# A change to a kernel

A Trainium2 kernel in Tile. Each change is traced through the code before it is run; then its result is given, and at the end why.

## The inputs

From the reference program:

~~~python
D_MODEL = 2048
BATCH = 1
SEQ = 256
DEPTH = 1
HEAD_DIM = 64
N_Q_HEADS = 16
N_KV_HEADS = 2
GQA_GROUP = N_Q_HEADS // N_KV_HEADS
ATTN_WIDTH = N_Q_HEADS * HEAD_DIM
KV_WIDTH = N_KV_HEADS * HEAD_DIM
WINDOW = 128
BLOCK = 128
MIX_WIDTH = D_MODEL
CONV_WIDTH = MIX_WIDTH - ATTN_WIDTH
CONV_GROUP_SIZE = 64
N_CONV_GROUPS = CONV_WIDTH // CONV_GROUP_SIZE
CONV_KERNEL = 31
IN_WIDTH = ATTN_WIDTH + 2 * KV_WIDTH + 2 * CONV_WIDTH
D_FF = 5632
LN_EPS = 1e-5
DEEPNORM_ALPHA = (2.0 * DEPTH) ** 0.25
DEEPNORM_BETA = (8.0 * DEPTH) ** -0.25
ATTN_SCALE = 1.0 / math.sqrt(HEAD_DIM)
kernel_name = "hymba_swa_sink_conformer_conv_macaron_deepnorm"
_drawn_inputs = setup_inputs
def setup_inputs(seed: int = 0) -> dict:
    key = jax.random.key(seed)
    ks = jax.random.split(key, 24)
    L = DEPTH
    nrm = lambda k, shape, s: jax.random.normal(k, shape, jnp.float32) * s
    gain = lambda k, n: 1.0 + nrm(k, (L, n), 0.02)
    return {
        "x": nrm(ks[0], (BATCH, SEQ, D_MODEL), 1.0),
        "ffn1_w_gate": nrm(ks[1], (L, D_MODEL, D_FF), D_MODEL ** -0.5),
        "ffn1_w_up": nrm(ks[2], (L, D_MODEL, D_FF), D_MODEL ** -0.5),
        "ffn1_w_down": nrm(ks[3], (L, D_FF, D_MODEL), D_FF ** -0.5 * DEEPNORM_BETA),
        "ln1_g": gain(ks[4], D_MODEL),
        "ln1_b": nrm(ks[5], (L, D_MODEL), 0.02),
        "w_in": nrm(ks[6], (L, D_MODEL, IN_WIDTH), D_MODEL ** -0.5),
        "b_in": nrm(ks[7], (L, IN_WIDTH), 0.02),
        "attn_sinks": nrm(ks[8], (L, N_Q_HEADS), 0.5),
        "conv_dw_w": nrm(ks[9], (L, CONV_KERNEL, CONV_WIDTH), CONV_KERNEL ** -0.5),
        "conv_dw_b": nrm(ks[10], (L, CONV_WIDTH), 0.02),
        "conv_ln_g": gain(ks[11], CONV_WIDTH),
        "conv_ln_b": nrm(ks[12], (L, CONV_WIDTH), 0.02),
        "w_out": nrm(ks[13], (L, MIX_WIDTH, D_MODEL), MIX_WIDTH ** -0.5 * DEEPNORM_BETA),
        "b_out": nrm(ks[14], (L, D_MODEL), 0.02),
        "ln2_g": gain(ks[15], D_MODEL),
        "ln2_b": nrm(ks[16], (L, D_MODEL), 0.02),
        "ffn2_w_gate": nrm(ks[17], (L, D_MODEL, D_FF), D_MODEL ** -0.5),
        "ffn2_w_up": nrm(ks[18], (L, D_MODEL, D_FF), D_MODEL ** -0.5),
        "ffn2_w_down": nrm(ks[19], (L, D_FF, D_MODEL), D_FF ** -0.5 * DEEPNORM_BETA),
        "ln3_g": gain(ks[20], D_MODEL),
        "ln3_b": nrm(ks[21], (L, D_MODEL), 0.02),
    }
def setup_inputs(seed=0):
    import zlib
    import numpy as np
    out = dict(_drawn_inputs(seed))
    spreads = {}
    factors = {'ln1_g': 2.81,
     'b_in': 6.866,
     'attn_sinks': 48.72,
     'conv_dw_b': 6.252,
     'conv_ln_g': 102.507,
     'conv_ln_b': 102.192,
     'b_out': 29.601,
     'ln2_g': 2.712,
     'ln2_b': 2.874,
     'ln3_g': 23.669,
     'ln3_b': 22.844,
     'ln1_b': 5.714}
    for name, (base, spread) in spreads.items():
        noise = np.random.default_rng([zlib.crc32(name.encode()), seed]).standard_normal(out[name].shape)
        drawn = base * np.exp(spread * noise) if base else spread * noise
        out[name] = __import__('jax').numpy.asarray(drawn.astype(out[name].dtype))
    for name, factor in factors.items():
        out[name] = (out[name] * factor).astype(out[name].dtype)
    return out
~~~

## The kernel

This version passes the check below. Parts that the changes do not touch are left out, as marked.

~~~python
import math
from contextlib import ExitStack
import concourse.bass as bass
import concourse.tile as tile
from concourse import mybir
from concourse._compat import with_exitstack
from concourse.masks import make_identity
F32 = mybir.dt.float32
F32R = mybir.dt.float32r
BF16 = mybir.dt.bfloat16
I32 = mybir.dt.int32
AF = mybir.ActivationFunctionType
ALU = mybir.AluOpType
AX = mybir.AxisListType
PSUM = bass.MemoryType.PSUM
P = 128
D = 2048
S = 256
DFF = 5632
# ... lines 20 to 27 stand in the diff
    ((0, "S"), (2, "C"), (3, "C"), (1, "S"), (4, "C"), (5, "C"), (6, "C"), (7, "C")),
)
SUMMED = (0, 1)
JG = 2
NC_ = D // 512
# ... lines 33 to 39 left out
RSQRT_SEED = float(0x5F3759DF)
RAW_BUFS = 4
RING = 8
LEAD = 7
# ... lines 44 to 50 stand in the diff
ORDER = "ccqqccqqccqqcc"
CAP = 1.6
FILL = 4.0
CONV_AT = (1, 3, 1)
# ... lines 55 to 59 left out
ZB = 5
LN_AT = (
    {0: "z0 z1 z2 z3", 5: "t0 t1 | s0 s1", 6: "l t2 t3 | s2", 7: "l | s3", 8: "l", 9: "l"},
    {0: "z0 z1", 1: "l", 2: "l z2 z3", 3: "w", 6: "t0 t1 | s0", 7: "l t2 t3 | s1", 8: "l | s2", 9: "l | s3", 10: "l"},
)
ATT = ((1, 1, 3, 3, 6, 8, 9), (1, 2, 4, 4, 6, 8, 9))
# ... lines 66 to 71 stand in the diff
        self.xT, self.x_raw, self.xcat = xT, x_raw, xcat
        self.loaded = self.open = self.whole = self.done = self.used = self.now = 0
        self.jobs, self.ready, self.pending, self.sets = [], {}, [], 0
        self.later, self.background, self.backlog = [], None, 0.0
        self.paced, self.soon = False, []
        self.x_left, self.begun, self.places, self.make_places = KT // 2, 0, None, None
        self.most = len(sources)
        n = KT // 2
        self.order = [g * n + t for t in range(TURNS) for g in range(2)]
        self.order += [g * n + t for g in range(2) for t in range(TURNS, n)]
    def get_x(self, k0, nk):
        k = slice(k0, k0 + nk)
        src = self.xT[k0 // 2].rearrange("p (k n) -> p k n", k=2)
        self.nc.sync.dma_start(self.x_raw[:, k], src)
        self.jobs.append((None, self.x_raw[:, k], self.xcat[:, k]))
    def get(self, raw, n, at, width):
        src = self.sources[n][:, at : at + width] if n >= 4 else self.head[n, at // 512]
        self.nc.sync.dma_start(raw[:, at : at + width], src)
        self.jobs.append((n, raw[:, at : at + width], at))
# ... lines 91 to 95 left out
    def placed(self):
        if self.places is None and self.make_places is not None:
            self.places = self.make_places()
        return self.places is not None
    def load(self):
        while self.open < RAW_BUFS and self.loaded < len(self.sources):
            n = self.loaded
            if isinstance(self.sources[n], tuple):
# ... lines 104 to 106 left out
                continue
            if n < 4:
# ... lines 109 to 114 left out
                continue
            raw = self.raw()
            if n < len(self.order) and self.order[n] < KT // 2:
                self.get_x(2 * self.order[n], 2)
            self.get(raw, n, 0, 1024)
            self.jobs.append(("free", None, None))
    def load_set(self, n):
        k = 2 * (self.begun % 2)
        raws = [self.places[:, k], self.places[:, k + 1]]
        self.begun += 1
        self.sets += 1
        self.loaded += 4
        for raw, src in zip(raws, self.sources[n][0]):
            self.nc.sync.dma_start(raw, src)
        for i, work in enumerate((self.zeroth, self.first, self.second, self.third)):
            self.jobs.append((n + i, raws, work))
    def upper(self, n, raw):
        pair = [self.pool.tile([P, 1024], F32R, tag=t, name=f"{t}{n}", bufs=RING) for t in ("hi", "lo")]
        raw = raw if isinstance(raw, list) else [raw]
        w = raw[0].shape[1]
        parts = [[x_, *(t[:, i * w : (i + 1) * w] for t in pair)] for i, x_ in enumerate(raw)]
        for x_, hi, lo in parts:
            self.nc.scalar.copy(hi, x_)
        def lower():
            for x_, hi, lo in parts:
                self.nc.vector.tensor_tensor(out=lo, in0=x_, in1=hi.bitcast(F32), op=ALU.subtract)
            self.vector(1.14 if len(raw) * w == 1024 else 0.6)
            self.ready[n] = pair
# ... lines 143 to 152 left out
    def zeroth(self, n, raws):
        zero = self.upper(n, raws[0])
        self.flush()
        raws.append(zero)
    def first(self, n, raws):
        a, b = ([r[:, :512], r[:, 512:]] for r in raws[:2])
        t = [self.act.tile([P, 512], F32, tag="bc", name=f"sum{n}", bufs=BC) for _ in range(2)]
        raws.append(t)
# ... lines 161 to 178 left out
    def split(self):
# ... lines 180 to 182 left out
        n, raw, at = self.jobs.pop(0)
# ... lines 184 to 199 left out
        else:
# ... lines 201 to 204 left out
            cols = slice(at, at + raw.shape[1])
# ... lines 206 to 218 left out
    def ahead(self, most):
        while most > 0 and self.jobs:
            n = self.jobs[0][0]
            if n is not None and n >= min(self.used + LEAD, self.done + RING, self.most):
# ... lines 223 to 226 left out
    def can(self):
        n = self.jobs[0][0] if self.jobs else None
        return bool(self.jobs) and (n is None or n < min(self.used + LEAD, self.done + RING, self.most))
    def pace(self, us, ending=False):
        self.tensor(us)
        while self.backlog < AHEAD and not ending:
            more = self.can() or self.pending
            if self.soon and (not more or self.whole - self.used >= STOCK):
# ... lines 235 to 255 left out
    def until(self, n=None):
        self.most = len(self.sources) if n is None else self.used + n
    def at(self, delay, work, after=False):
        self.later.append((self.now + delay, after, work))
# ... lines 260 to 263 left out
    def tick(self, us):
        self.tensor(us)
        if self.background is not None:
            self.background()
    def step(self, us=2.6):
        self.now += 1
        self.tensor(us)
        for after in (False, True):
# ... lines 272 to 278 left out
        if self.background is not None:
# ... lines 280 to 284 left out
):
# ... lines 286 to 291 left out
    psA = ctx.enter_context(tc.tile_pool(name="psA", bufs=2, space=PSUM))
    psB, psC = (ctx.enter_context(tc.tile_pool(name=n, bufs=2, space=PSUM)) for n in ("psB", "psC"))
    xcat = act.tile([P, KT, 2, S], F32R, tag="xcat", name="xcat0")
    sources = []
    def add_set(kind, both):
        sources.extend(both if kind == "C" else [(both, n) for n in range(4)])
    def down_order(n):
        half = n // 2
        order = [(c, t) for c in range(NC_) for t in range(half)]
        if n <= NT:
            return order
        return sorted(order, key=lambda x_: (x_[0] // 2, x_[0] < 2 and x_[1] >= half - 2, x_[0], x_[1]))
    def add_ffn(wu, wd, plain):
        for (j0, j1), kinds in zip(PARTS, KINDS):
            for g in range(j0 // JG, j1 // JG, 2):
                if g < plain:
                    sources.extend(wu[g + i, q, h] for i in range(2) for q in range(4) for h in range(2))
# ... lines 309 to 318 stand in the diff
    first = len(sources)
    sources.extend(win[i, h] for i in range(26) for h in range(2))
    for half in (0, 1):
        for c in range(NC_):
            sources.extend(wout[c, 2 * half + g, h] for g in range(2) for h in range(2))
    second = len(sources)
# ... lines 325 to 329 left out
    def new_tokens():
        return act.tile([P, 2, D], F32, tag="xt", name="xt", bufs=1)
    xts = [new_tokens()]
    st = Steps(nc, wpool, sources, head, pooled, xT, xts[0].rearrange("p b (k n) -> p (b k) n", n=S), xcat)
# ... lines 334 to 336 left out
    idle = psA.tile([P, 2, 512], F32, tag="gu", name="idle")
    for _ in range(WARM):
# ... lines 339 to 363 left out
    keep = ctx.enter_context(tc.tile_pool(name="keep", bufs=1, space=bass.MemoryType.DRAM))
    sides = [keep.tile([2, P, D], F32, tag=f"y{n}", name=f"y{n}", bufs=1) for n in range(2)]
    def keep_tokens():
        for n in range(2 * NC_):
            b, cols = n // NC_, slice(n % NC_ * 512, (n % NC_ + 1) * 512)
            def one(b=b, cols=cols):
                t = act.tile([P, 512], F32, tag="bc", name="some", bufs=BC)
                nc.gpsimd.dma_start(t, x[b * P : (b + 1) * P, cols])
                def two():
                    nc.scalar.mul(t, t, ALPHA)
# ... lines 374 to 386 stand in the diff
        return t
    waiting = []
    def settle():
        if waiting:
            waiting.pop(0)()
    def evacuate(ps, b, c, factor, stats, stay=False, at=0):
        width = ps.shape[1]
        x_ = xts[0][:, b, c * 512 + at : c * 512 + at + width]
        y = ps if stay else x_
        nc.vector.scalar_tensor_tensor(out=y, in0=ps, scalar=factor, in1=x_, op0=ALU.mult, op1=ALU.add)
        st.vector(0.66, 0.3)
        if stats is not None:
            settle()
            w = 512 * NC_ // stats[b].shape[1]
            for g in range(0, width, w):
                nc.vector.bn_stats(out=stats[b][:, (512 * c + at + g) // w, :], in_=y[:, g : g + w])
    def new_stats(name, parts=1):
        tiles = [small.tile([P, NC_ * (1 + b), 6], F32, tag=f"st{b}", name=f"{name}{b}", bufs=1) for b in range(2)]
        return [t[:, : NC_ * (parts if b else 1)] for b, t in enumerate(tiles)]
    def rsqrt(var, y, between=()):
# ... lines 407 to 415 left out
        for _ in range(3):
# ... lines 417 to 420 left out
    def norm_to_features(b, stats, par, gcol, xc):
        mv, r = par[:, b, 0:2], par[:, b, 2:3]
        behind = BEHIND if gcol > 0 else SKEW
        zs, tps = {}, []
        def turn(c):
            if c % 2 == 0:
                tps.append(psA.tile([P, 2, 4, P], F32, tag="gu", name=f"tp{b}_{c}"))
            tp = tps[c // 2][:, c % 2]
            for k in range(4):
                nc.tensor.transpose(tp[:, k], zs[c][:, k * P : (k + 1) * P], ident)
        def scale(c):
            tp = tps[c // 2][:, c % 2]
            k4, cols = slice(4 * c, 4 * c + 4), slice(b * P, (b + 1) * P)
            full = zs[c].rearrange("p (k n) -> p k n", k=4)
            for k in range(4):
                g, be = (lnp[:, gcol + n, 4 * c + k : 4 * c + k + 1] for n in range(2))
                nc.scalar.activation(full[:, k], tp[:, k], AF.Identity, scale=g, bias=be)
            nc.scalar.copy(xc[:, k4, 0, cols], full)
            waiting.append(lambda: nc.vector.tensor_tensor(
                out=xc[:, k4, 1, cols], in0=full, in1=xc[:, k4, 0, cols].bitcast(F32), op=ALU.subtract
            ))
        def centre(c):
            zs[c] = act.tile([P, 512], F32, tag="z", name=f"z{b}_{c}", bufs=ZB)
            nc.vector.scalar_tensor_tensor(
                out=zs[c], in0=xts[0][:, b, c * 512 : (c + 1) * 512], scalar=mv[:, 0:1],
                in1=rp.to_broadcast([P, 512]), op0=ALU.subtract, op1=ALU.mult,
            )
        parts = {"z": centre, "t": turn, "s": scale, "l": lambda c: settle(), "w": lambda c: st.until()}
        if b == 0:
            st.until(behind)
        nc.vector.bn_aggr(out=mv, in_=stats[b].rearrange("p c s -> p (c s)"))
# ... lines 452 to 454 left out
        for at, plan in LN_AT[b].items():
            at += behind - SKEW if b == 1 and at >= SKEW else 0
            for late, names in enumerate(plan.split("|")):
                for name in names.split():
                    work = lambda part=parts[name[0]], c=int(name[1:] or 0): part(c)
                    work() if at == 0 else st.at(at, work, late == 1)
    stored = []
    def residuals(par, row, more, eng, start, every):
# ... lines 463 to 472 left out
        for c in range(NC_):
            at = start + 1 + c * every
            def get(c=c, at=at):
                g, be = row_chunk(row, c, f"rg{row}_{c}"), row_chunk(row + 1, c, f"rb{row}_{c}")
                bo = row_chunk(more, c, f"ro{row}_{c}") if more is not None else None
                ys = [xts[0][:, b, c * 512 : (c + 1) * 512] for b in range(2)]
                def on(out, a, b_, op):
                    if eng is nc.vector and op is ALU.add:
                        return lambda: nc.gpsimd.dma_start(out, b_, accum_op=ALU.add)
                    def work():
                        eng.tensor_tensor(out=out, in0=a, in1=b_, op=op)
                        if eng is nc.vector:
                            st.vector(0.6)
                    return (lambda: st.soon.append(work)) if st.paced else work
                work = [lambda: nc.scalar.mul(be, be, ALPHA)]
                if more is not None:
                    work.append(on(be, be, bo, ALU.add))
                for b in range(2):
                    work.append(lambda b=b: nc.scalar.activation(
# ... lines 492 to 494 left out
                if eng is nc.vector:
                    for b in range(2):
                        work.append(lambda b=b: store(b))
                def store(b):
                    nc.gpsimd.dma_start(sides[1][b, :, c * 512 : (c + 1) * 512], ys[b])
                    stored.append((b, c))
                for n, x_ in enumerate(work):
                    st.at(5 + n if more is not None else 3 + n // 3, x_, True)
            st.at(at, get, True)
    def norm_to_rows(b, stats, par, gb, store, kept):
        mv, r = par[:, b, 0:2], par[:, b, 2:3]
        ys = [xts[0][:, b, c * 512 : (c + 1) * 512] for c in range(NC_)]
        ins = [kept.get((b, c), [ys[c]]) for c in range(NC_)]
        nc.vector.bn_aggr(out=mv, in_=stats[b].rearrange("p c s -> p (c s)"))
        def parts(c):
            at = 0
            for y in ins[c]:
                yield y, slice(at, at + y.shape[1])
                at += y.shape[1]
        def scaled(c):
            for y, cols in parts(c):
                nc.vector.scalar_tensor_tensor(
                    out=y, in0=y, scalar=mv[:, 0:1], in1=gb[c][0][:, cols], op0=ALU.subtract, op1=ALU.mult
                )
        def last(c):
            for y, cols in parts(c):
                nc.vector.scalar_tensor_tensor(
                    out=ys[c][:, cols], in0=y, scalar=r, in1=gb[c][1][:, cols], op0=ALU.mult, op1=ALU.add
                )
            store(b, c, ys[c], nc.sync)
        if b == 0:
            scaled(0)
            rsqrt(mv[:, 1:2], r, [lambda c=c: scaled(c) for c in range(1, NC_)])
# ... lines 528 to 542 left out
        if b == 0:
            for c in range(NC_):
                last(c)
        else:
            for work, c in ((scaled, 1), (scaled, 2), (last, 1), (last, 2), (scaled, 3)):
                work(c)
            last(3)
            store(b, 0, ys[0], nc.scalar)
    def mm3(ps, s_hi, s_lo, m_hi, m_lo, start, stop):
        nc.tensor.matmul(ps, s_hi, m_hi, start=start, stop=False)
# ... lines 553 to 559 stand in the diff
            x_ = [block(y, k0 + k, b) for y in lhs]
            n = slice(q * 512, (q + 1) * 512)
            mm3(ps, *x_, w[0][:, n], w[1][:, n], k == 0, k == nk - 1)
    def token_mm_part(ps, lhs, t, nk, b, w, low):
        for q in range(2):
            k = 2 * t + q
            at = (slice(None), k, slice(b * P, (b + 1) * P))
            n = slice(q * 512, (q + 1) * 512)
# ... lines 568 to 572 left out
    def token_group(xc, skew):
        lhs = (xc[:, :, 0, :], xc[:, :, 1, :])
        ps = [(psB, psC)[b].tile([P, 512], F32, tag="acc", name=f"grp{b}") for b in range(2)]
        held = []
        for b in range(2 if skew else 0):
            for t in range(skew):
                if b == 0:
                    held.append(st.take())
# ... lines 581 to 585 left out
                if t == skew - 1:
# ... lines 587 to 590 left out
        for t in range(skew, KT // 2):
# ... lines 592 to 597 left out
    def first_groups(xc, done, begun):
        lhs = (xc[:, :, 0, :], xc[:, :, 1, :])
        both = [[p.tile([P, 512], F32, tag="acc", name=f"grp{b}") for b, p in enumerate((psB, psC))]]
        gu = psA.tile([P, 2, 512], F32, tag="gu", name="grp")
        both.append([gu[:, 0], gu[:, 1]])
        n = 0
        while n < len(st.order):
            if n < 2 * TURNS:
                w = [st.take(), st.take()]
                t = st.order[n]
                for q in range(2):
                    for g in range(2):
                        if n + q == 0:
                            begin(both[g], lhs, w[g])
                            continue
                        for b in range(2):
                            k = 2 * t + q
                            at = (slice(None), k, slice(b * P, (b + 1) * P))
                            cols = slice(q * 512, (q + 1) * 512)
                            mm3(both[g][b], lhs[0][at], lhs[1][at], w[g][0][:, cols], w[g][1][:, cols], False, False)
# ... lines 618 to 623 left out
                continue
            g, t = divmod(st.order[n], KT // 2)
            if n == 2 * TURNS:
                begun()
# ... lines 628 to 635 left out
    def begin(ps, lhs, w):
        for i, (x_, y) in enumerate(((0, 0), (1, 0), (0, 1))):
            for b in range(2):
                nc.tensor.matmul(
                    ps[b], lhs[x_][:, 0, b * P : (b + 1) * P], w[y][:, :512], start=i == 0, stop=False
                )
    def tokens_by_pairs(lhs, k0, nk, factor):
        half = nk // 2
        for c in range(NC_):
            sums = [psB.tile([P, 512], F32, tag="acc", name=f"acc{b}") for b in range(2)]
            for t in range(0, half, 2):
                pair = []
                for b in range(2):
                    for n in range(2):
                        if b == 0:
                            pair.append(st.take())
                        token_mm(sums[b], lhs, k0, t + n, nk, b, pair[n])
# ... lines 653 to 655 left out
                            st.tick(1.36)
                    if t == half - 2:
                        evacuate(sums[b], b, c, factor, None)
                    st.step(1.36)
# ... lines 660 to 674 stand in the diff
                    kept[1, c] = [sums[c][1]] if c < NC_ - 1 else halves
            w = st.take()
            token_mm(sums[c][0], lhs, k0, t, nk, 0, w)
# ... lines 678 to 684 stand in the diff
                st.release()
            if t == half - 1 and not held:
                evacuate(sums[c][1], 1, c, factor, stats, kept is not None and c > 0)
            if n == len(order) - 1 and skew:
                finish(0)
            st.step()
        for n, (c, t, w) in enumerate(held):
            if kept is not None and n == skew - 2:
                for h, ps in enumerate(halves):
                    for _, t, w in held[n:]:
                        for q in range(2):
                            k = 2 * t + q
                            x_ = [block(y, k0 + k, 1) for y in lhs]
                            m = slice(q * 512 + h * 256, q * 512 + (h + 1) * 256)
                            mm3(ps, *x_, w[0][:, m], w[1][:, m], k == nk - 4, k == nk - 1)
                    evacuate(ps, 1, c, factor, stats, True, h * 256)
                for _ in range(2):
                    st.release()
                finish(1)
                break
            ends = kept is not None and n == skew - 3
            token_mm(sums[c][1], lhs, k0, t, 2 * t + 2 if ends else nk, 1, w)
            if ends:
                evacuate(sums[c][1], 1, c, factor, None)
            st.release()
            if t == half - 1:
                evacuate(sums[c][1], 1, c, factor, stats, kept is not None and c > 0)
            if n == skew - 1:
                finish(1)
            st.step()
    def by_sums(kinds, blocks, out, shared):
        one, seven = (p.tile([P, 512], F32, tag="acc", name="sum") for p in (psB, psC))
        mid = psA.tile([P, 2, 512], F32, tag="gu", name="sum")
        two, four = (p.tile([P, 512], F32, tag="acc", name="sum") for p in (psB, psC))
        end = psA.tile([P, 2, 512], F32, tag="gu", name="sum")
        bank = {1: one, 7: seven, 5: mid[:, 0], 6: mid[:, 1], 2: two, 4: four, 3: end[:, 0], 0: end[:, 1]}
        final = kinds.rindex("S")
        uses = {k: kinds.count("S") for k in (1, 5, 6, 7)}
        uses |= {k: kinds.count("S") + 2 * kinds.count("C") for k in (2, 3, 4)} | {0: 2 * kinds.count("C")}
        left, ending = dict(uses), [False]
        def product(k, x_, w, half):
            cols = slice(half * 512, (half + 1) * 512)
            left[k] -= 1
            mm3(bank[k], *x_, w[0][:, cols], w[1][:, cols], left[k] == uses[k] - 1, left[k] == 0)
            st.pace(PACE, ending[0])
        for n, kind in enumerate(kinds):
            if kind == "S":
                at = lambda name, n=n: blocks(n, name)
                u = [st.take() for _ in range(2)]
                product(1, at("11"), u[0], 0)
                product(5, at("S1"), u[1], 0)
                product(6, at("S2"), u[1], 1)
                u.append(st.take())
                product(7, at("S3"), u[2], 0)
# ... lines 739 to 742 left out
                u.append(st.take())
                product(4, at("22"), u[3], 0)
                product(3, at("S4"), u[2], 1)
# ... lines 746 to 751 left out
                continue
            for i, (p, q) in enumerate(((2, 4), (3, 0))):
                w = st.take()
                for k, row, at in ((p, "1", (0, i)), (q, "2", (1, i))):
                    ending[0] = n == len(kinds) - 1 and k in (3, 0)
                    for half in range(2):
                        product(k, blocks(n, row + "12"[half]), w, half)
                    if n == len(kinds) - 1 and i == 0:
                        out(at, bank[k])
                if n == len(kinds) - 1 and i == 1:
                    for k, at in ((p, (0, i)), (q, (1, i))):
# ... lines 763 to 778 stand in the diff
                st.vector(0.62, 0.3)
            def shared(bank, tmp=tmp):
                tmp.extend(act.tile([P, 512], F32, tag="z", name="part", bufs=ZB) for k in range(4))
                nc.scalar.mul(tmp[0], bank[1], factor)
                add(tmp[1], bank[6], tmp[0])
# ... lines 784 to 789 stand in the diff
                place = side[1 - at[0], :, (c + at[1]) * 512 : (c + at[1] + 1) * 512]
                if more:
                    nc.gpsimd.dma_start(place, t, accum_op=ALU.add)
# ... lines 793 to 799 stand in the diff
            xs = pool.tile([P, len(SUMMED), 2, 4, P], F32R, tag="xs", name="xs", bufs=1)
            def sums_of(n):
                k = 2 * SUMMED[n]
                full = act.tile([P, 2, 2, P], F32, tag="z", name="full", bufs=ZB)
                part = act.tile([P, 4, P], F32, tag="z", name="sums", bufs=ZB)
                both = [x_[:, k : k + 2].bitcast(F32) for x_ in lhs]
                nc.vector.tensor_tensor(
                    out=full.rearrange("p k b n -> p k (b n)"), in0=both[0], in1=both[1], op=ALU.add
                )
                block_sums(part, [full[:, 0, 0], full[:, 0, 1], full[:, 1, 0], full[:, 1, 1]])
                nc.scalar.copy(xs[:, n, 0], part)
                nc.vector.tensor_tensor(out=xs[:, n, 1], in0=part, in1=xs[:, n, 0].bitcast(F32), op=ALU.subtract)
            def block_sums(out, x_):
                for o, y, z, op in (
                    (out[:, 0], x_[0], x_[2], ALU.add), (out[:, 2], x_[1], x_[0], ALU.subtract),
                    (out[:, 1], out[:, 0], x_[1], ALU.subtract), (out[:, 3], x_[3], out[:, 1], ALU.subtract),
# ... lines 816 to 818 left out
            def up_blocks(t, name):
                if name[0] == "S":
                    return [xs[:, SUMMED.index(t), i, int(name[1]) - 1] for i in range(2)]
                k, b = 2 * t + int(name[1]) - 1, 2 - int(name[0])
                return [x_[:, k, b * P : (b + 1) * P] for x_ in lhs]
# ... lines 824 to 830 stand in the diff
                    if not gated:
                        gated.append(pool.tile([P, 4, 4, 2, 32], F32, tag="ht", name="ht"))
                    f = slice(2 * (g % 2), 2 * (g % 2) + 2)
                    sides = [x_.rearrange("p (f j n) -> p f j n", f=2, j=4) for x_ in (sl, ps[:, JG * P :])]
                    nc.vector.tensor_tensor(out=gated[0][:, f, :, b], in0=sides[0], in1=sides[1], op=ALU.mult)
                    st.vector(0.33)
                def group(g, ps):
                    for b in range(2):
                        sl = act.tile([P, JG * P], F32, tag="z", name="sl", bufs=ZB)
                        nc.scalar.activation(sl, ps[b][:, : JG * P], AF.Silu)
# ... lines 841 to 847 stand in the diff
                    far = dram.tile([4, 32, 4, 2 * P], F32, tag="far", name="far")
                    for t in range(4):
                        nc.gpsimd.dma_start(far[:, :, t].rearrange("f r n -> r f n"), hr[32 * t : 32 * t + 32])
                    hf = pool.tile([P, 8 * P], F32, tag="ht", name="hf")
                    nc.gpsimd.dma_start(hf, far.rearrange("f r t n -> (f r) (t n)"))
                    def parted(at, src):
                        hi, lo = (x_[:, at : at + src.shape[1]] for x_ in (hh, hl))
                        if len(src.shape) == 4:
                            hi, lo = (x_.rearrange("p k (t i) -> p k t i", t=4) for x_ in (hi, lo))
                        nc.scalar.copy(hi, src)
                        nc.vector.tensor_tensor(out=lo, in0=src, in1=hi.bitcast(F32), op=ALU.subtract)
# ... lines 859 to 878 stand in the diff
                        st.vector(0.62, 0.3)
                    def shared(bank):
                        tmp.extend(act.tile([P, 512], F32, tag="z", name="part", bufs=ZB) for k in range(4))
                        nc.scalar.copy(tmp[0], bank[1])
                        add(tmp[1], bank[6], tmp[0])
# ... lines 884 to 891 stand in the diff
                        nc.scalar.activation(y[:, : JG * P], y[:, : JG * P], AF.Silu)
                    def gates():
                        for at, k in places.items():
                            gate(g + at[1], 1 - at[0], tmp[k], tmp[k][:, : JG * P])
                        turn((g - j0 // JG) // 2, gated.pop())
                    by_sums("".join(kind for _, kind in ups), lambda n, name: up_blocks(ups[n][0], name), out, shared)
                    st.at(1, gates)
                g = j0 // JG
                if part == 0:
                    if xc is xcat:
                        first_groups(xc, group, lambda: [
                            st.at(2 * m + 1, lambda m=m: sums_of(m), True) for m in range(len(SUMMED))
                        ])
                        begun()
                    else:
                        group(0, token_group(xc, skew))
                        begun()
                        group(1, token_group(xc, 0))
                        for m in range(len(SUMMED)):
                            st.at(2 * m + 2, lambda m=m: sums_of(m), True)
                        group(2, token_group(xc, 0))
                        group(3, token_group(xc, 0))
# ... lines 914 to 927 stand in the diff
    lnp = const.tile([P, 4, KT], F32, name="lnp")
    const.tile([P, 40], F32, name="fill")
    def begun1():
        load_constants()
        nc.sync.dma_start(lnp, ln_cols)
        keep_tokens()
    def more_places():
        return act.tile([P, 4, 1024], F32, tag="xt", name="more", bufs=1)
# ... lines 936 to 942 stand in the diff
    nc.gpsimd.memset(eps, EPS)
    def prepare3(pool):
        nc.scalar.activation(small.tile([P, 1], F32, tag="rs_v", name="rs_s"), eps, AF.Sqrt)
        for c in range(NC_):
            g = act.tile([P, 512], F32, tag="z", name=f"g3{c}", bufs=ZB)
            nc.sync.dma_start(g, rows[5, c * 512 : (c + 1) * 512].partition_broadcast(P))
            rows3.append((g, row_chunk(6, c, f"b3{c}")))
    def store(b, c, y, queue):
        queue.dma_start(out[b * P : (b + 1) * P, c * 512 : (c + 1) * 512], y)
# ... lines 952 to 958 stand in the diff
    psA, psB, psC = env["psA"], env["psB"], env["psC"]
    x1, mm3, tokens_by = env["x1"], env["mm3"], env["tokens_by"]
    bias, cw_sb, cp_sb, nsink, psink = (env[k] for k in ("bias", "cw_sb", "cp_sb", "nsink", "psink"))
    ident, mask = env["ident"], env["mask"]
    blk = [slice(b * P, (b + 1) * P) for b in range(2)]
    with tc.tile_pool(name="mix", bufs=1) as pool:
# ... lines 965 to 976 left out
        def turn_first():
            tq = psA.tile([P, 2, 512], F32, tag="gu", name="tq")
# ... lines 979 to 991 left out
        def features(ps):
            for half in range(2):
                w = st.take()
                for narrow in range(2):
                    for q in range(8):
                        k = 8 * half + q
                        n = slice(q * P, (q + 1) * P)
# ... lines 999 to 1005 left out
                if half == 0:
                    st.step(1.64)
        def joined(ps, out, bias_col=None):
            part = pool.tile([P, S], F32, tag="sg", name="part", bufs=2)
            nc.scalar.copy(part, ps[:, S:])
            taps(FILL)
            if bias_col is None:
                nc.vector.tensor_tensor(out=out, in0=ps[:, :S], in1=part, op=ALU.add)
            else:
                nc.vector.scalar_tensor_tensor(
                    out=out, in0=ps[:, :S], scalar=bias_col, in1=part, op0=ALU.add, op1=ALU.add
# ... lines 1017 to 1022 left out
        def start(lane, i, hc, taps_, ends):
            acc = psC.tile([P, 512], F32, tag="acc", name="conv")[:, :S]
            last = len(taps_) - 1 if ends else None
            lane.extend((k, n == 0, n == last, i, hc, acc) for n, k in enumerate(taps_))
            return acc
        def fill(lane, other):
            if todo:
                i, hc = todo.pop(0)
                starts.append(i)
                start(lane, i, hc, range(CK), True)
            elif len(starts) == NT and len(other) > 3:
                half = [x_[0] for x_ in other[:-1]][len(other) // 2 :]
                i, hc = other[0][3:5]
                other[:] = [x_ for x_ in other if x_[0] not in half]
                acc = start(lane, i, hc, half, False)
                starts.append(lambda: nc.vector.tensor_tensor(out=cv[:, i], in0=acc, in1=cv[:, i], op=ALU.add))
# ... lines 1039 to 1050 left out
        def tap(k, first, last, i, hc, acc):
            out, x_, w = cv[:, i] if last else acc, hc[:, k : k + S], cw_sb[:, i, k : k + 1]
# ... lines 1053 to 1074 left out
        def attend(i):
            qT = qTs.pop(i)
            sc = psA.tile([P, 2, 512], F32, tag="gu", name="sc")
# ... lines 1078 to 1120 left out
            def turn():
                tp = psA.tile([P, 2, 512], F32, tag="gu", name="tp")
                for h in range(2):
                    for n in range(3):
                        nc.tensor.transpose(
                            tp[:, h, n * P : (n + 1) * P], pr[:, h, n * P : (n + 1) * P], ident
                        )
                nc.scalar.copy(pT, tp[:, :, : 3 * P])
                st.tensor(0.7)
                tps.append(tp)
# ... lines 1131 to 1147 left out
        st.background = taps
        nconv, nq = 0, 2
        for kind in ORDER:
# ... lines 1151 to 1168 left out
            tk = psA.tile([P, 2, 512], F32, tag="gu", name="tk")
# ... lines 1170 to 1187 left out
                zt = psA.tile([P, 2, 512], F32, tag="gu", name="zt")
# ... lines 1189 to 1209 left out
        st.background = conv_end
# ... lines 1211 to 1215 left out
        stats = env["new_stats"]("stm")
        x2 = act.tile([P, KT, 2, S], F32R, tag="xcat", name="xcat2")
# ... lines 1218 to 1221 left out
def _layout(inputs):
# ... lines 1223 to 1225 left out
    def cols(w, n):
        return halves(w.reshape(KT, P, n, P).transpose(2, 1, 0, 3).reshape(n, P, KT * P))
    def halves(w):
# ... lines 1229 to 1242 left out
    order = np.concatenate([qcols, np.arange(1024, 3328)])
# ... lines 1244 to 1246 left out
    for kind in ORDER:
# ... lines 1248 to 1281 left out
def kernel(**inputs):
# ... lines 1283 to 1287 left out
    for name, a in _layout(inputs).items():
        a = np.ascontiguousarray(a)
        arrays[f"in_{name}"] = a
        args.append(nc.dram_tensor(f"in_{name}", a.shape, mybir.dt.from_np(a.dtype), kind="ExternalInput").ap())
    args.append(nc.dram_tensor("out_0", (S, D), F32, kind="ExternalOutput").ap())
# ... lines 1293 to 1297 left out
~~~

## The check

Each version is built for the chip and then run in the instruction-level simulator with its race detector on. The run must end, and the outputs must be finite and agree with the reference within bounds. A version can fail by a data race, a semaphore race, a deadlock, NaN or inf, wrong values, a read of memory that it has not written, or a refusal by the build. The simulator fills memory that was never written with NaN and refuses most reads of bytes that still belong to an earlier tile. Tile gives a tile its slot at its first write; tiles of one tag take their slots in the order in which the code first writes them, while other ready work may be reordered; a deadlock over slots is found when the kernel is built.

## Change 1, to the kernel above

~~~diff
--- before.py
+++ after.py
@@ -20,8 +20,8 @@
 KT = D // P
 JT = DFF // P
 PARTS = ((0, 16), (16, 32), (32, 44))
-KINDS = ("SCCSCSCC", "SCCSCSCC", None)
-BLOCKS = {"S": 7, "C": 4}
+KINDS = ("SCCSCSCC", "SCCSCSCC", "SCCSCC")
+BLOCKS = {"S": 7, "C": 4, "L": 8}
 UP = (
     ((2, "C"), (3, "C"), (0, "S"), (4, "C"), (1, "S"), (5, "C"), (6, "C"), (7, "C")),
     ((0, "S"), (2, "C"), (3, "C"), (1, "S"), (4, "C"), (5, "C"), (6, "C"), (7, "C")),
@@ -44,7 +44,7 @@
 SKEW = 6
 BEHIND = 7
 AHEAD = 1.2
-PACE = 0.68
+PACE = 0.64
 STOCK = 3
 LAST = 8
 BC = 6
@@ -66,6 +66,8 @@
 ENGINES = {getattr(mybir.EngineType, e) for e in ("PE", "DVE", "Activation", "Pool", "SP")}
 def up_of(g, j0, plain):
     return 0 if g == plain else 2 if g == j0 // JG else 1
+def blocks_of(columns):
+    return lambda kind: BLOCKS["L" if kind == "S" and columns < NC_ else kind]
 class Steps:
     def __init__(self, nc, pool, sources, head, pooled, xT, x_raw, xcat):
         self.nc, self.pool, self.sources, self.head, self.pooled = nc, pool, sources, head, pooled
@@ -309,10 +311,10 @@
                 else:
                     for t, kind in UP[up_of(g, j0, plain)]:
                         add_set(kind, [wu[g + i, t // 2, t % 2] for i in range(2)])
-            if kinds is None:
-                sources.extend(wd[c, j0 // 4 + t // 2, t % 2] for c, t in down_order(j1 - j0))
-                continue
             for c in range(0, NC_, 2):
+                if c > 0 and j1 == JT:
+                    sources.extend(wd[c + i, t // 2, t % 2] for i in range(2) for t in range(j0 // 2, j1 // 2))
+                    continue
                 for t, kind in enumerate(kinds, j0 // 2):
                     add_set(kind, [wd[c + i, t // 2, t % 2] for i in range(2)])
     add_ffn(wu1, wd1, 2)
@@ -374,13 +376,13 @@
                     nc.gpsimd.dma_start(sides[0][b, :, cols], t, accum_op=ALU.add)
                 st.at(2, two, True)
             st.at(96 + 8 * n, one, True)
-    def tokens_back(side):
-        xts[0] = new_tokens()
-        st.places = st.make_places = None
-        for h in range(2):
-            for b in range(2):
-                cols = slice(h * 1024, (h + 1) * 1024)
-                nc.gpsimd.dma_start(xts[0][:, b, cols], side[b, :, cols])
+    def tokens_back(side, h):
+        if h == 1:
+            xts[0] = new_tokens()
+            st.places = st.make_places = None
+        for b in range(2):
+            cols = slice(h * 1024, (h + 1) * 1024)
+            nc.gpsimd.dma_start(xts[0][:, b, cols], side[b, :, cols])
     def row_chunk(r, c, name):
         t = act.tile([P, 512], F32, tag="bc", name=name, bufs=BC)
         nc.sync.dma_start(t, rows[r, c * 512 : (c + 1) * 512].partition_broadcast(P))
@@ -553,7 +555,10 @@
         nc.tensor.matmul(ps, s_hi, m_lo, start=False, stop=False)
         nc.tensor.matmul(ps, s_lo, m_hi, start=False, stop=stop)
     def block(x_, k, b):
-        return x_[:, k, b * P : (b + 1) * P] if x_.shape[2] == S else x_[:, 2 * k + b]
+        if x_.shape[2] == S:
+            return x_[:, k, b * P : (b + 1) * P]
+        kinds = KINDS[-1]
+        return x_[:, sum(4 if y == "C" else 8 for y in kinds[: k // 2]) + 2 * (k % 2) + b]
     def token_mm(ps, lhs, k0, t, nk, b, w):
         for q in range(2):
             k = 2 * t + q
@@ -660,15 +665,17 @@
     def tokens_by(lhs, k0, nk, factor, stats, finish, kept=None, lag=0):
         half = nk // 2
         order = down_order(nk)
+        if k0 == 0:
+            order = [x_ for x_ in order if x_[0] > 1]
         skew = 0 if finish is None else SKEW if kept is None else LAST
         held, sums, halves = [], {}, []
         for n, (c, t) in enumerate(order):
             if t == 0:
                 sums[c] = [psB.tile([P, 512], F32, tag="acc", name="acc0")]
-                if kept is not None and c in (1, 2):
-                    gu = psA.tile([P, 2, 512], F32, tag="gu", name="acc1")
-                    sums[c].append(gu[:, 0])
-                    halves.append(gu[:, 1, :256])
+                if kept is not None and c == 2:
+                    gus = [psA.tile([P, 2, 512], F32, tag="gu", name="acc1") for _ in range(2)]
+                    sums[c].append(gus[0][:, 0])
+                    halves.extend(gu[:, 1, :256] for gu in gus)
                 else:
                     sums[c].append(psC.tile([P, 512], F32, tag="acc", name="acc1"))
                 if kept is not None and c > 0:
@@ -678,7 +685,7 @@
             if t == half - 1:
                 evacuate(sums[c][0], 0, c, factor, stats)
             held.append((c, t, w))
-            behind = lag if n < half - 1 else 0 if n < len(order) - skew else len(order)
+            behind = len(order) if n >= len(order) - skew else lag if n < half - 1 else 0
             while len(held) > behind:
                 c1, t1, w1 = held.pop(0)
                 token_mm(sums[c1][1], lhs, k0, t1, nk, 1, w1)
@@ -763,16 +770,16 @@
                         out(at, bank[k])
                 st.release()
                 st.step(0)
-    def down_by_sums(hh, hl, kinds, factor, side, more):
-        firsts = [sum(BLOCKS[k] for k in kinds[:t]) for t in range(len(kinds))]
+    def down_by_sums(hh, hl, kinds, factor, side, more, columns, last):
+        firsts = [sum(map(blocks_of(columns), kinds[:t])) for t in range(len(kinds))]
         places = {
-            "S": ("11", "22", "12", "S1", "S2", "S3", "S4"),
+            "S": ("21", "11", "22", "12", "S1", "S2", "S3", "S4")[-blocks_of(columns)("S"):],
             "C": ("21", "11", "22", "12"),
         }
         def blocks(t, name):
             n = firsts[t] + places[kinds[t]].index(name)
             return hh[:, n], hl[:, n]
-        for c in range(0, NC_, 2):
+        for c in range(0, columns, 2):
             tmp, places_ = [], {(0, 0): 0, (0, 1): 2, (1, 0): 1, (1, 1): 3}
             def add(out, ps, other):
                 nc.vector.scalar_tensor_tensor(out=out, in0=ps, scalar=factor, in1=other, op0=ALU.mult, op1=ALU.add)
@@ -784,6 +791,8 @@
                 add(tmp[2], bank[5], tmp[1])
                 add(tmp[1], bank[7], tmp[1])
                 add(tmp[3], bank[5], tmp[1])
+                if last is not None:
+                    last()
             def leave(at, ps, c=c, tmp=tmp):
                 t = tmp[places_[at]]
                 add(t, ps, t)
@@ -793,7 +802,7 @@
                 else:
                     nc.gpsimd.dma_start(place, t)
             by_sums(kinds, blocks, leave, shared)
-    def ffn(xc, tag, skew, begun, prepare, finish, places, back, kept=None):
+    def ffn(xc, tag, skew, begun, prepare, finish, places, kept=None):
         with tc.tile_pool(name=f"ffn{tag}", bufs=2) as pool:
             st.act, st.make_places = act, places
             lhs = (xc[:, :, 0, :], xc[:, :, 1, :])
@@ -824,7 +833,8 @@
             for part, ((j0, j1), kinds) in enumerate(zip(PARTS, KINDS)):
                 n = j1 - j0
                 ends = part == len(PARTS) - 1
-                count = 2 * n if kinds is None else sum(BLOCKS[k] for k in kinds)
+                columns = 2 if ends else NC_
+                count = sum(map(blocks_of(columns), kinds))
                 hh, hl = (pool.tile([P, count, P], F32R, tag=t, name=f"{t}{part}", bufs=1) for t in ("hh", "hl"))
                 gated = []
                 def gate(g, b, ps, sl):
@@ -841,7 +851,7 @@
                         gate(g, b, ps[b], sl)
                     if g % 2:
                         turn(g // 2, gated.pop())
-                def turn(g, ht, hh=hh, hl=hl, kinds=kinds):
+                def turn(g, ht, hh=hh, hl=hl, kinds=kinds, ends=ends, of=blocks_of(columns)):
                     hr = pool.tile([P, 4, 2 * P], F32, tag="ht", name="hr")
                     nc.vector.transpose(hr.rearrange("p f n -> p (f n)"), ht.rearrange("p f j b n -> p (f j b n)"))
                     st.vector(1.25)
@@ -859,20 +869,19 @@
                         st.vector(src.shape[1] * 0.13 + 0.08)
                     def split(hf, t):
                         full = hf.rearrange("p (t k i) -> p k t i", t=4, k=8)
-                        if kinds is None:
-                            return parted(8 * g + 4 * t, full[:, 4 * t : 4 * t + 4])
                         kind = kinds[2 * g + t]
-                        at = sum(BLOCKS[k] for k in kinds[: 2 * g + t])
+                        at = sum(map(of, kinds[: 2 * g + t]))
                         some = full[:, 4 * t : 4 * t + 4]
                         if kind == "C":
                             return parted(at, some)
                         sums = act.tile([P, 4, P], F32, tag="z", name="sums", bufs=ZB)
                         view = sums.rearrange("p k (t i) -> p k t i", t=4)
                         block_sums(view, [some[:, k] for k in range(4)])
-                        parted(at, some[:, 1:])
-                        parted(at + 3, sums)
+                        n = of(kind) - 4
+                        parted(at, some[:, 4 - n :])
+                        parted(at + n, sums)
                     st.at(6, lambda: st.soon.extend([lambda t=t: split(hf, t) for t in range(2)]))
-                def pair(g, ups, last):
+                def pair(g, ups):
                     tmp, places = [], {(0, 0): 0, (0, 1): 2, (1, 0): 1, (1, 1): 3}
                     def add(out, ps, other):
                         nc.vector.tensor_tensor(out=out, in0=ps, in1=other, op=ALU.add)
@@ -884,8 +893,6 @@
                         add(tmp[2], bank[5], tmp[1])
                         add(tmp[1], bank[7], tmp[1])
                         add(tmp[3], bank[5], tmp[1])
-                        if last is not None:
-                            last()
                     def out(at, ps):
                         y = tmp[places[at]]
                         add(y, ps, y)
@@ -914,14 +921,26 @@
                     g = plain = 2 if xc is xcat else 4
                 st.paced = True
                 while g < j1 // JG:
-                    pair(g, UP[up_of(g, j0, plain)], back if kinds is None and g + 2 >= j1 // JG else None)
+                    pair(g, UP[up_of(g, j0, plain)])
                     g += 2
-                if kinds is not None:
-                    down_by_sums(hh, hl, kinds, 0.5, sides[xc is not xcat], part > 0 or xc is not xcat)
+                side = sides[xc is not xcat]
+                down_by_sums(
+                    hh, hl, kinds, 0.5, side, part > 0 or xc is not xcat, columns, (lambda: tokens_back(side, 1)) if ends else None
+                )
+                if not ends:
                     continue
+                tokens_back(side, 0)
                 st.paced = False
-                st.at(6, lambda: prepare(pool))
+                st.at(1, lambda: prepare(pool))
                 stats = new_stats(f"st{tag}", 1 if kept is None else 2)
+                def stats_of(b, c):
+                    w = 512 * NC_ // stats[b].shape[1]
+                    for g in range(0, 512, w):
+                        y = xts[0][:, b, c * 512 + g : c * 512 + g + w]
+                        nc.vector.bn_stats(out=stats[b][:, (512 * c + g) // w, :], in_=y)
+                for c in range(2):
+                    for b in range(2):
+                        st.at(4 + 2 * c + b, lambda b=b, c=c: stats_of(b, c))
                 tokens_by((hh, hl), 0, n, 0.5, stats, lambda b: finish(b, stats), kept)
     def params(name):
         return small.tile([P, 2, 4], F32, tag=name, name=name, bufs=1)
@@ -936,7 +955,7 @@
     x1 = act.tile([P, KT, 2, S], F32R, tag="xcat", name="xcat1")
     par1, par2, par3 = params("par1"), params("par2"), params("par3")
     ffn(xcat, "1", 0, begun1, lambda pool: None, lambda b, s: norm_to_features(b, s, par1, 0, x1),
-        lambda: None if st.x_left else more_places(), lambda: tokens_back(sides[0]))
+        lambda: None if st.x_left else more_places())
     x2 = mixer(tc, nc, locals())
     rows3, kept = [], {}
     eps = small.tile([P, 1], F32, tag="eps", name="eps", bufs=1)
@@ -952,7 +971,7 @@
     ffn(
         x2, "2", BEHIND, lambda: residuals(par2, 3, None, nc.vector, 1, 2), prepare3,
         lambda b, s: norm_to_rows(b, s, par3, rows3, store, kept),
-        lambda: more_places() if len(stored) == 2 * NC_ else None, lambda: tokens_back(sides[1]), kept,
+        lambda: more_places() if len(stored) == 2 * NC_ else None, kept,
     )
 def mixer(tc, nc, env):
     act, small, st = env["act"], env["small"], env["st"]
~~~

### Trace

1. The hunks in order.
 - `KINDS[2]` becomes `"SCCSCC"`, and `BLOCKS` gains `"L": 8`.
 - `PACE` becomes 0.64, and `blocks_of` is new.
 - The `sources` order for the last down part changes.
 - `tokens_back(side, h)` loads one half of tag `xt`.
 - `block` has a new index into `hh`/`hl`.
 - `tokens_by` drops c=0,1 when `k0 == 0`, takes two psA tiles at c=2, and reorders `behind`.
 - `down_by_sums` gains `columns` and `last`.
 - `ffn` loses `back` and `pair` loses `last`; `count`, `turn` and `split` use `blocks_of`.
 - `prepare` moves to delay 1, and `stats_of` (bn_stats on xts) is new.

2. Sources against consumption. Part 2 is j0=32, j1=44. For c=0, `enumerate(kinds, 16)` gives t=16..21, so six sets with `wd[0 or 1, 8..10, t % 2]`: 4+2+2+4+2+2 = 16 pieces. `columns` is 2, so `down_by_sums` runs c=0 only. Each S takes four pieces and each C takes two, which is 16. For c=2 the list is `wd[2]` t=16..21, then `wd[3]` the same. `down_order(12)` filtered to c>1 gives (2,0..5),(3,0..5) under either branch: the sort key is (1, False, c, t). The orders agree.

3. Does the filter on `k0 == 0` hit the mixer? The mixer's calls are left out. Its first half of wout has k0=0 and its second k0=8; `tokens_by_pairs` takes `(lhs, k0, nk, factor)` with no stats, which fits the first half, and `tokens_by` with a finish fits the second. Nothing printed contradicts this, and no fault is shown.

4. Layout of `hh`. With `columns=2`, S has 8 blocks: `places` sliced `[-8:]` is 21,11,22,12,S1..S4. `split` gives n=4, writes `some[:, 0:]` at `at` and sums at `at + 4`. For four columns n=3: `some[:, 1:]` at `at`, sums at `at + 3`, names `[-7:]` = 11,22,12,S1..S4, as before. Starts for SCCSCC are 0,8,12,16,24,28, total 32. `block` for k=0,b=0 gives 0; k=6,b=1 gives 8+4+4+1 = 17, name "11" of set 3, which by `2 - int(name[0])` is b=1, first k. k=11,b=1 gives 28+3 = 31, the last block. Raw blocks are ordered 2*(k%2)+b for both kinds. The tag maximum stays 41 blocks (3*7+5*4), so no space grows.

5. Are all blocks written before the products read them? The last up pair's `gates` runs at delay 1, `turn` adds delay 6, and `split` of sets 4 and 5 then goes to `st.soon`. Sets 4 and 5 are read after S C C S. Each C gives two `st.step(0)`, so four in all; the steps of an S are in left-out lines. At one step per piece, 12 steps pass before set 4, and the splits enter at about step 7, with many `pace` calls left. The passing parts have 18 by that count before set 6. The margin shrinks from 11 to 5 steps. At one step per S the splits would come too late. The printed lines do not decide it, so it stays as the chief risk. Sets 0 to 3 come from pairs that end at least a full up pair earlier.

6. The `xt` slot. `last()` runs in `shared`, after the last S has used its products on banks 1,5,6,7. That is the last S set of the ffn, so `load_set` does not need `st.places` again in this ffn. `new_tokens` waits for the reads of "more", vector and scalar work already traced. The h=1 DMAs read columns 1024..2047 of `side`, last written in part 1; Tile orders the DRAM tile's accesses. No cycle forms.

7. h=0. `leave` accumulates the part-2 result into columns 0..1023 with `accum_op`, then `tokens_back(side, 0)` reads them. The Trainium skill warns, in "DMA: Bandwidth & Descriptors", that a DMA reading what another wrote needs its completion semaphore, even on one queue. The accesses are on a tracked DRAM tile, traced write then read, so Tile emits that wait. Columns of h=1 are added only by `evacuate` at c=2,3 with factor 0.5. No contribution is lost or doubled.

8. `tokens_by` in ffn1: 12 items, skew 6. n=0..5 release at once; at n=5 `held` is empty and b=1 of c=2 is evacuated. n=6..11 hold six pieces. In ffn2 skew is 8: n=0..3 release, n=4..11 hold eight, equal to `RING`. Under the old expression n=4 would have taken `lag`; the new test order closes that. Afterwards held[1] is (2,5), evacuated with stay; held[5] is (3,3), `nk`=8, stop at k=7; held[6:] covers k=8..11, starting at `nk - 4` = 8. Coverage is full.

9. PSUM. At c=2 two gu tiles are made: `gus[0][:, 0]` accumulates, and both `[:, 1, :256]` serve as halves. `mid` and `end` have been evacuated by the traced `add` calls. The second tile's first write comes with halves[1]. Does VectorE on `gus[0][:, 0]` meet TensorE in the same bank? The "PSUM — Partial Sum Buffer" page of the Trainium skill makes collisions per bank and quadrant; these are separate 2 KiB banks. Tags `acc` hold at most two each. `kept[1, 1]` is no longer set, and `kept.get` falls back to `ys[1]`, which now holds that result.

10. Stats. `stats_of` runs at delays 4,5,6,7, while `finish(0)` is called at n=11 after eleven steps. For ffn2 b=1, w=256 and c=0,1 fill columns 0..3; `evacuate` fills 4..7. With w=512 each c fills one. All stats are written before `bn_aggr`, and scaling in place is later. The input is fp32 SBUF, at most 512 wide, legal on VectorE.

11. `prepare3` at delay 1 takes four `z` slots out of five and four `bc` out of six. Earlier `z` users are the four `tmp` tiles, whose last DMA is already traced. Late splits of sets 4 and 5 are C and take no `z` tile. No S work remains to want `bc`. No slot cycle.

12. Names. `ffn` is called with seven or eight arguments matching the new signature; `pair` no longer reads `last`; `side` is bound before the lambda. `PACE` alters only the queueing against matmuls of the work that `pace` issues; together with step 5 it could delay `soon`, but a starved `can()` also runs that list.

13. Weighing: indices, sources, banks and the `xt` exchange all close. The riskiest access is the product on set 4 of part 2, closed only if the hidden S branch steps more than once per S, as `take`/`release` by piece suggests. Failing that it would be a read of unwritten `hh`. The forecast is a pass.

Verdict before the run: it passes the check (chance of passing: 77 in 100).

### Result

The version passed the check.

## Why change 1 passed

A near version read memory that it had not written, or went out of bounds:

~~~text
RuntimeError: Attempt to read data for psum tensor acc1_14535 (id: 274) accessed memory that's potentially conflicting with
  - sum_14254 (line 724, id: 269)
~~~

From that version to this one:

~~~diff
--- before.py
+++ after.py
@@ -686,5 +686,5 @@
                 evacuate(sums[c][0], 0, c, factor, stats)
             held.append((c, t, w))
-            behind = lag if n < half - 1 else 0 if n < len(order) - skew else len(order)
+            behind = len(order) if n >= len(order) - skew else lag if n < half - 1 else 0
             while len(held) > behind:
                 c1, t1, w1 = held.pop(0)
~~~

The change most easily broke in the tail of `tokens_by` for the second ffn. That tail assumes that exactly `skew` pieces are still held. Now `down_order(12)`, filtered to c of 2 and 3, gives 12 items. `half` is 6, `skew` is `LAST` = 8, and `lag` is 0.

The near version tests `n < half - 1` first. At n=4 it takes `lag`, so that piece is spent and only n=5..11, seven pieces, remain. At tail index 6 (`n == skew - 2`), `held[n:]` is only (3, 5), so k is 10 and 11. The start flag `k == nk - 4` needs k=8 and is never true. The matmuls into `halves` therefore run without a start, over PSUM bytes that still belong to an earlier tile. This fits the message: `acc1` conflicts with `sum`, likely the `mid` or `end` tile of `by_sums` under psA tag `gu`. The message does not name the half.

`behind = len(order) if n >= len(order) - skew` is tested first here, so n=4..11 keeps eight pieces. `held[5]` is (3, 3) and stops at k=7. `held[6:]` is (3, 4) and (3, 5), k=8..11, with the start at k=8. The deciding rule is in the code. That the checker refuses bytes of an earlier tile comes from the check's text and the message.

The trace in hindsight. The forecast was right. Step 8 decided it: it noticed that n=4 would have taken `lag`, and its counts of eight held pieces and k=8..11 hold. It did not follow the old order to its end, seven held pieces and no start.



Step 13 ranked the product on set 4 as riskiest; the near run shows the tail count was the sharper danger. Step 5 rested on left-out steps of the S branch, step 3 on left-out mixer calls. The pass settles both in the simulator: the splits come in time, and the `k0 == 0` filter does no harm. It settles nothing about the chip.

To carry over. When a change shortens a list whose tail is held back by a fixed count, recount the held items where the head and tail conditions overlap, and check that the matmul carrying the start flag is still reached.
